# A change to a kernel

A Trainium2 kernel in raw Bass. Each change is traced through the code before it is run; then its result is given, and at the end why.

## The inputs

From the reference program:

~~~python
D_MODEL = 2048
BATCH = 1
SEQ = 256
DEPTH = 1
CHUNK = 64
N_META = 16
ATT_HEADS = 16
ATT_HEAD_DIM = 128
ATT_WIDTH = ATT_HEADS * ATT_HEAD_DIM
CONV_WIDTH = D_MODEL
CONV_GROUPS = 16
CONV_K = 3
Q_BLOCK = 128
EPS = 1e-6
_IN_SIZES = (ATT_WIDTH, ATT_WIDTH, ATT_WIDTH, ATT_HEADS, ATT_WIDTH,
             CONV_WIDTH, CONV_WIDTH, CONV_WIDTH, CONV_WIDTH, D_MODEL, D_MODEL)
N_IN = 4 * ATT_WIDTH + ATT_HEADS + 4 * CONV_WIDTH + 2 * D_MODEL
kernel_name = "fox_shortconv_gated_hybrid_block"
_drawn_inputs = setup_inputs
def setup_inputs(seed: int = 0) -> dict:
    key = jax.random.key(seed)
    ks = jax.random.split(key, 11)
    f32 = jnp.float32
    x = jax.random.normal(ks[0], (BATCH, SEQ, D_MODEL), f32)
    meta_tokens = jax.random.normal(ks[1], (N_META, D_MODEL), f32)
    norm_gain = 1.0 + 0.01 * jax.random.normal(ks[2], (DEPTH, D_MODEL), f32)
    w_in = jax.random.normal(ks[3], (DEPTH, D_MODEL, N_IN), f32) * D_MODEL ** -0.5
    b_f = (jnp.linspace(1.0, 6.0, ATT_HEADS, dtype=f32)[None, :]
           + 0.1 * jax.random.normal(ks[4], (DEPTH, ATT_HEADS), f32))
    conv_w = jax.random.normal(ks[5], (DEPTH, CONV_K, CONV_WIDTH), f32) * CONV_K ** -0.5
    w_att_o = jax.random.normal(ks[6], (DEPTH, ATT_WIDTH, D_MODEL), f32) * ATT_WIDTH ** -0.5
    w_conv_o = jax.random.normal(ks[7], (DEPTH, CONV_WIDTH, D_MODEL), f32) * CONV_WIDTH ** -0.5
    w_out = jax.random.normal(ks[8], (DEPTH, D_MODEL, D_MODEL), f32) * D_MODEL ** -0.5
    final_gain = 1.0 + 0.01 * jax.random.normal(ks[9], (D_MODEL,), f32)
    return {"x": x, "meta_tokens": meta_tokens, "norm_gain": norm_gain, "w_in": w_in,
            "b_f": b_f, "conv_w": conv_w, "w_att_o": w_att_o, "w_conv_o": w_conv_o,
            "w_out": w_out, "final_gain": final_gain}
def setup_inputs(seed=0):
    import zlib
    import numpy as np
    out = dict(_drawn_inputs(seed))
    spreads = {}
    factors = {}
    for name, (base, spread) in spreads.items():
        noise = np.random.default_rng([zlib.crc32(name.encode()), seed]).standard_normal(out[name].shape)
        drawn = base * np.exp(spread * noise) if base else spread * noise
        out[name] = __import__('jax').numpy.asarray(drawn.astype(out[name].dtype))
    for name, factor in factors.items():
        out[name] = (out[name] * factor).astype(out[name].dtype)
    return out
~~~

## The kernel

This version passes the check below. Parts that the changes do not touch are left out, as marked.

~~~python
from contextlib import ExitStack
import concourse.bass as bass
from concourse import mybir
F32 = mybir.dt.float32
F32R = mybir.dt.float32r
ALU = mybir.AluOpType
ACT = mybir.ActivationFunctionType
AX = mybir.AxisListType
P = 128
D = 2048
SEQ = 256
META = 16
TOK = META + SEQ
HEADS = 16
DH = 128
TAPS = 3
EPS = 1e-6
SCALE = DH ** -0.5
NEG = -1e30
KT = D // P
PAIRS = KT // 2
# ... lines 22 to 26 left out
UNIT = 1024
RAW, RING, LEAD = 4, 8, 5
UK = 4
PER = KT // UK
N_CONV, N_F, N_MERGE, N_ATT, N_OUT = 4 * PER, 2, 2 * PER, 4 * PER, 2 * KT
U_CONV = 0
U_F = U_CONV + N_CONV * PAIRS
U_MC = U_F + N_F
U_ATT = U_MC + N_MERGE * PAIRS
U_MA = U_ATT + N_ATT * PAIRS
U_OUT = U_MA + N_MERGE * PAIRS
UNITS = U_OUT + N_OUT
OUT_STEP = 8
OUT_K = OUT_STEP // 2
# ... lines 41 to 46 stand in the diff
FREE_B = FREE_A
FREE_C = {"conv": 1, "f": 1 + PAIRS, "att": 2 + PAIRS, "out": 2 + 3 * PAIRS}
FREE_E = {"conv": 1, "att": 1 + PAIRS, "out": 1 + 3 * PAIRS}
def hybrid_block(nc, x, meta_tokens, norm_gain, w_in, b_f, conv_w, w_att_o, w_conv_o, w_out,
                 final_gain, neg_c_dram, out):
    at, end = {}, {}
    base = (nc.sbuf_base + 31) // 32 * 32
# ... lines 54 to 66 left out
    def place(reg, name, shape, dtype=F32):
        t = nc.alloc_sbuf_tensor_at(name, shape, dtype, offset=at[reg])
        size = 4
        for s in shape[1:]:
            size *= s
        at[reg] += (size + 31) // 32 * 32
        assert at[reg] <= end[reg], name
        return t
    misc = lambda name, shape, dtype=F32: place("misc", name, shape, dtype)
    ident = misc("ident", [P, P])
    chan_rows = misc("chan_rows", [(TAPS + 1) * KT, P])
    chan = misc("chan", [P, TAPS + 1, KT])
    bf = misc("bf", [HEADS, 1])
    mask = misc("mask", [P, SC])
# ... lines 81 to 86 stand in the diff
    meta_sumsq = misc("meta_sumsq", [META, 1])
    y_sumsq = misc("y_sumsq", [P, 8])
    y_mean = misc("y_mean", [P, 8])
# ... lines 90 to 95 left out
    rden = misc("rden", [P, 2, 2])
# ... lines 97 to 100 left out
    x_nat = place("o", "x_nat", [P, 2, D])
    meta_nat = place("o", "meta_nat", [META, D])
    square = place("m", "square", [P, 2, D])
# ... lines 104 to 113 stand in the diff
    conv = [place("m", f"conv{j}", [P, 2, SEQ]) for j in range(TAPS)]
    conv_gated = place("m", "conv_gated", [P, 2, SEQ])
    at["m"] = m_at
# ... lines 117 to 125 left out
    neg_cb = place("m", "neg_cb", [P, 2, TOK])
    bias = place("m", "bias", [P, 2, SC])
    k_hi = place("m", "k_hi", [P, 2, TOK], F32R)
# ... lines 129 to 142 stand in the diff
    at["h"], at["o"], at["p"] = h_at, o_at, p_at
    x_res = place("h", "x_res", [P, 2, D])
    gain_b = place("h", "gain_b", [P, D])
# ... lines 146 to 149 left out
    with ExitStack() as ctx:
        ps = ctx.enter_context(nc.psum_tensor("ps", [P, 8, 512], F32))
        sem = lambda name: ctx.enter_context(nc.semaphore(name))
        x_landed = [[sem(f"x_landed{t}{c}") for c in range(2)] for t in range(2)]
# ... lines 154 to 159 left out
        w_split = sem("w_split")
        w_used = sem("w_used")
        free = {A: sem("free_a"), B: sem("free_b"), C: sem("free_c"), E: sem("free_e")}
        consts = sem("consts")
        ones_made = sem("ones_made")
        ss_act, ss_dve = sem("ss_act"), sem("ss_dve")
        var_done, rstd_done = sem("var_done"), sem("rstd_done")
        normed = [sem(f"normed{t}") for t in range(3)]
        chan_t, chan_done = sem("chan_t"), sem("chan_done")
        h_turned, h_rounded, h_split = sem("h_turned"), sem("h_rounded"), sem("h_split")
        conv_step, conv_sig = sem("conv_step"), sem("conv_sig")
# ... lines 171 to 176 stand in the diff
        att_step, z_exp = sem("att_step"), sem("z_exp")
        merge_step, m_rounded, m_split = sem("merge_step"), sem("m_rounded"), sem("m_split")
        y_ready = sem("y_ready")
        x_res_landed, gain_landed = sem("x_res_landed"), sem("gain_landed")
        y_added, y_ss, y_gained, y_var, y_rstd = (
            sem("y_added"), sem("y_ss"), sem("y_gained"), sem("y_var"), sem("y_rstd"))
# ... lines 183 to 190 stand in the diff
        Y_LAST = (1, 4)
        def h_bank(k):
            return 2 + k % 6
        def count(i, per, c):
            return c if i is None else i * per + c
        @block.sync
        def _(sp):
            def load(i, per, c, src, k=UK):
                sp.wait_ge(w_split, count(i, per, c + 1))
                dst = w_raw[:, c % RAW, :].rearrange("p (k n) -> p k n", k=k)
                sp.dma_start(dst, src).then_inc(w_landed[c % RAW], 16)
# ... lines 202 to 230 left out
            sp.wait_ge(w_used, RING + U_OUT)
            sp.dma_start(x_res[:], x.rearrange("(t p) d -> p t d", p=P)).then_inc(x_res_landed, 16)
            sp.dma_start(gain_b[:], final_gain.partition_broadcast(P)).then_inc(gain_landed, 16)
            for t in range(2):
                for side, n, cols in ((0, 2 * t + 1, slice(0, HALF)), (1, t + 1, slice(UNIT, D)),
                                      (0, 2 * t + 2, slice(HALF, UNIT))):
                    sp.wait_ge(y_scaled[side], n)
                    sp.dma_start(out[t * P:(t + 1) * P, cols], y[:, t, cols]).then_inc(stored, 16)
            sp.wait_ge(stored, 6 * 16)
        @block.gpsimd
        def _(pool):
# ... lines 242 to 250 stand in the diff
                                    compare_op=ALU.is_ge, fill=NEG, base=K0, channel_multiplier=1
                                    ).then_inc(consts, 1)
            for n, (t, rows) in enumerate(((2, META), (0, P), (1, P))):
# ... lines 254 to 258 left out
            with pool.Fori(0, PAIRS) as i:
                pool.wait_ge(bias_landed, i * 16 + 16)
                pool.wait_ge(free[C], i * 2 + FREE_C["att"])
# ... lines 262 to 270 left out
        def _(act):
            def round_unit(i, per, c):
                act.wait_ge(w_landed[c % RAW], count(i, per // RAW * 16, c // RAW * 16 + 16))
                act.wait_ge(w_used, count(i, per, c + 1))
                nc.scalar.copy(w_hi[:, c % RING, :], w_raw[:, c % RAW, :]).then_inc(w_rounded, 1)
            act.dma_start(meta_nat[:], meta_tokens).then_inc(meta_landed, 16)
            act.wait_ge(ones_made, 3)
            nc.scalar.activation(warm_up[:], minus_half[:], ACT.Square).then_inc(warm, 1)
            for t in range(2):
                for c in range(2):
                    cols = slice(c * D // 2, (c + 1) * D // 2)
                    act.wait_ge(x_landed[t][c], 16)
                    nc.scalar.activation(square[:, t, cols], x_nat[:, t, cols], ACT.Square,
                                         accum_out=sumsq[:, t, c:c + 1]).then_inc(ss_act, 1)
            round_unit(None, 0, 0)
# ... lines 286 to 292 stand in the diff
            for n in range(PER + 1, LEAD + 1):
                round_unit(None, 0, n)
            with act.Fori(0, PAIRS) as i:
                for j in range(1, N_CONV + 1):
                    round_unit(i, N_CONV, U_CONV + j + LEAD)
# ... lines 298 to 307 stand in the diff
            nc.scalar.activation(f_e[:], f_na[:], ACT.Exp).then_inc(f_act, 1)
            act.wait_ge(f_act, 1)
            nc.scalar.activation(f_l[:], f_e[:], ACT.Ln, bias=1.0).then_inc(f_act, 1)
            act.wait_ge(f_dve, 4)
            act.dma_start(neg_c_dram, neg_c[:]).then_inc(c_stored, 16)
            with act.Fori(0, PAIRS) as i:
# ... lines 314 to 322 stand in the diff
                    round_unit(i, N_ATT, U_ATT + j + LEAD)
                    if j == 2:
                        act.wait_ge(bias_made, count(i, 1, 1))
# ... lines 326 to 338 stand in the diff
                            for t, keys in enumerate((slice(0, K0), slice(K0, SC))):
                                last = nc.scalar.activation(probs[:, b, keys], probs[:, b, keys], ACT.Exp,
                                                            bias=nmax[:, b, t:t + 1],
                                                            accum_out=den[:, b, t:t + 1])
# ... lines 343 to 368 stand in the diff
                for j in range(RING):
                    round_unit(i, RING, U_OUT + 1 + LEAD + j)
            for n in range(UNITS - rest % RING, UNITS):
# ... lines 372 to 382 left out
        def _(dve):
            def split_unit(i, per, c):
# ... lines 385 to 390 stand in the diff
            nc.vector.tensor_tensor_reduce(out=square_meta[:], in0=meta_nat[:], in1=meta_nat[:], scale=1.0,
                                           scalar=0.0, op0=ALU.mult, op1=ALU.add,
                                           accum_out=meta_sumsq[:]).then_inc(ss_dve, 1)
            dve.wait_ge(ss_dve, 1)
            nc.vector.tensor_scalar(var[0:META, 2:3], meta_sumsq[:], 1.0 / D, EPS, ALU.mult,
                                    ALU.add).then_inc(var_done, 1)
# ... lines 397 to 399 left out
            for t in range(2):
# ... lines 401 to 407 left out
                for c in range(4):
                    cols = slice(c * D // 4, (c + 1) * D // 4)
# ... lines 410 to 415 left out
            dve.wait_ge(chan_done, 1)
            for k in range(KT):
# ... lines 418 to 425 stand in the diff
                dve.sem_inc(free[bank], 1)
            for n in range(KT // UK, LEAD + 1):
                split_unit(None, 0, n)
            with dve.Fori(0, PAIRS) as i:
                def step(n):
                    dve.wait_ge(conv_step, count(i, CONV_STEPS, n))
                for j in range(1, N_CONV + 1):
                    split_unit(i, N_CONV, U_CONV + j + LEAD)
                    if j == 2 * PER:
                        dve.wait_ge(w_used, count(i, N_CONV, RING + U_CONV + j))
                        dve.wait_ge(free[A], count(i, 1, FREE_A["conv"]))
# ... lines 437 to 439 left out
                        for tap in range(TAPS):
                            if tap > 0:
                                step(tap)
                            for b in range(2):
                                w = chan[:, tap, bass.ds(i * 2 + b, 1)]
                                shifted = cu[:, b, tap:tap + SEQ]
                                if tap == 0:
                                    last = nc.vector.tensor_scalar(conv[0][:, b, :], shifted, w, None, ALU.mult)
                                else:
                                    last = nc.vector.scalar_tensor_tensor(
                                        out=conv[tap][:, b, :], in0=shifted, scalar=w,
                                        in1=conv[tap - 1][:, b, :], op0=ALU.mult, op1=ALU.add)
# ... lines 452 to 469 stand in the diff
            dve.wait_ge(w_used, RING + U_F + N_F)
            dve.wait_ge(bf_landed, 16)
            nc.vector.tensor_scalar(f_x[:], ps[0:HEADS, C, 0:TOK], bf[:], None, ALU.add
                                    ).then_inc(free[C], 1)
            dve.wait_ge(free[C], FREE_C["f"] + 1)
# ... lines 475 to 480 left out
            nc.vector.tensor_tensor(f_nlog[:], f_l[:], f_mn[:], ALU.subtract).then_inc(f_dve, 1)
            dve.wait_ge(f_dve, 3)
            nc.vector.tensor_tensor_scan(out=neg_c[:], data0=f_one[:], data1=f_nlog[:], initial=0.0,
                                         op0=ALU.mult, op1=ALU.add).then_inc(f_dve, 1)
# ... lines 485 to 494 stand in the diff
                for j in range(1, N_ATT + 1):
                    split_unit(i, N_ATT, U_ATT + j + LEAD)
                    if j == PER:
                        dve.wait_ge(kq_rounded, count(i, 2, 1))
# ... lines 499 to 514 stand in the diff
                        dve.wait_ge(bias_made, count(i, 1, 2))
                        nc.vector.scalar_tensor_tensor(out=probs[:], in0=ps[:, C:C + 2, 0:SC], scalar=SCALE,
                                                       in1=bias[:], op0=ALU.mult, op1=ALU.add
                                                       ).then_inc(free[C], 1)
                        dve.wait_ge(free[C], count(i, 2, FREE_C["att"] + 1))
                        nc.vector.tensor_reduce(smax[:, :, 0], probs[:, :, 0:K0], AX.X, ALU.max)
                        nc.vector.tensor_reduce(smax[:, :, 1], probs[:, :, K0:SC], AX.X, ALU.max
                                                ).then_inc(att_step, 1)
                        step(1)
                        nc.vector.tensor_scalar(nmax[:], smax[:], -1.0, None, ALU.mult).then_inc(att_step, 1)
                    if j == 12:
                        dve.wait_ge(exp_done, count(i, 1, 1))
# ... lines 527 to 565 stand in the diff
                nc.vector.tensor_tensor(m_lo[:, bass.ds(i * 2, 2), :], prod2[:],
                                        m_hi[:, bass.ds(i * 2, 2), :].bitcast(F32), ALU.subtract
                                        ).then_inc(m_split, 1)
            rest = UNITS - (U_OUT + 1 + LEAD)
# ... lines 570 to 576 left out
            for n, (t, cols) in enumerate(Y_PIECES):
# ... lines 578 to 589 left out
                else:
                    dve.wait_ge(y_var, n)
                    last = nc.vector.scalar_tensor_tensor(out=y_mean[:, n:n + 1], in0=y_sumsq[:, n:n + 1],
                                                          scalar=1.0 / D, in1=y_mean[:, n - 1:n],
                                                          op0=ALU.mult, op1=ALU.add)
                last.then_inc(y_var, 1)
                if n in Y_LAST:
                    dve.wait_ge(y_gained, n + 1)
                    dve.wait_ge(y_rstd, t + 1)
                    nc.vector.tensor_scalar(y[:, t, UNIT:D], y_gain[:, t, UNIT:D], rstd[:, t:t + 1], None, ALU.mult
# ... lines 600 to 606 stand in the diff
                cols = part.stop - part.start
                for kk in range(k_in):
                    k = kt0 + kk
                    if before:
# ... lines 611 to 620 stand in the diff
                        after(k)
            def product(dst, a_hi, a_lo, b_hi, b_lo, start=True, stop=True):
# ... lines 623 to 628 stand in the diff
            rows = (TAPS + 1) * KT
            nc.tensor.transpose(ps[:, 0, 0:rows], chan_rows[:], ident[0:rows, 0:rows]).then_inc(chan_t, 1)
            pe.wait_ge(chan_done, 1)
            def turn(k):
# ... lines 633 to 638 left out
                for t in range(2):
                    if k % 4 == 0:
                        pe.wait_ge(normed[t], k // 4 + 1)
                    last = nc.tensor.transpose(ps[:, h_bank(k), META + t * P:META + (t + 1) * P],
                                               x_nat[:, t, ch], ident[:])
                last.then_inc(h_turned, 1)
            def conv_pair(i, first):
                for j in range(first, N_CONV):
                    bank = (A, B, C, E)[j // PER]
                    if j % PER == 0:
# ... lines 649 to 655 stand in the diff
                def before(k):
                    pe.wait_ge(h_split, k + 1)
# ... lines 658 to 687 stand in the diff
                                                  (slice(P, 2 * P), slice(0, TOK), slice(K0, SC))):
                                last = product(ps[:, C + b, dst], q_hi[:, b, qs], q_lo[:, b, qs],
                                               k_hi[:, b, keys], k_lo[:, b, keys])
                        last.then_inc(s_done, 1)
                    if j == 12:
# ... lines 693 to 729 stand in the diff
                    bank = (A, B)[j // PER]
                    if j % PER == 0:
# ... lines 732 to 739 stand in the diff
                last = product(ps[:, OUT_BANK[c] + 2 * t + q, :], m_hi[:, k, toks], m_lo[:, k, toks],
                               w_hi[:, slot, w], w_lo[:, slot, w], start=(k == 0), stop=(k == KT - 1))
                if k == KT - 1:
                    last.then_inc(y_ready, 1)
                return last
            for u in range(N_OUT - RING):
                k, c = u // OUT_STEP * OUT_K + u % OUT_K, u // OUT_K % 2
                if k == 0:
                    for bank, name in (((C, FREE_C), (E, FREE_E)), ((A, FREE_A), (B, FREE_B)))[c]:
                        pe.wait_ge(free[bank], name["out"])
# ... lines 750 to 786 left out
~~~

## The check

Each version is built for the chip and then run in the instruction-level simulator with its race detector on. The run must end, and the outputs must be finite and agree with the reference within bounds. A version can fail by a data race, a semaphore race, a deadlock, NaN or inf, wrong values, a read of memory that it has not written, or a refusal by the build. The simulator fills memory that was never written with NaN and refuses most reads of bytes that still belong to an earlier tile.

## Change 1, to the kernel above

~~~diff
--- before.py
+++ after.py
@@ -41,6 +41,8 @@
 HALF = 512
 K0 = META + P
 SC = K0 + TOK
+TAIL = 2 * META
+HI, LO = 0, 1
 OUT_BANK = (4, 0)
 A, B, C, E = 0, 2, 4, 6
 FREE_A = {"conv": 1, "mc": 1 + PAIRS, "att": 1 + 2 * PAIRS, "ma": 1 + 4 * PAIRS, "out": 1 + 5 * PAIRS}
@@ -81,6 +83,8 @@
     gate = misc("gate", [P, 2, SEQ])
     prod = misc("prod", [P, 2, SEQ])
     prod2 = misc("prod2", [P, 2, SEQ])
+    joined = misc("joined", [P, 2, SEQ])
+    tail_row = misc("tail_row", [2 * META, 2])
     sumsq = misc("sumsq", [P, 2, 2])
     sums = misc("sums", [P, 2])
     warm_up = misc("warm_up", [P, 4])
@@ -104,10 +108,8 @@
     p_at = at["p"]
     square_meta = place("p", "square_meta", [META, D])
     at["o"], at["m"], at["p"] = o_at, m_at, p_at
-    h_hi = place("h", "h_hi", [P, KT, TOK], F32R)
-    h_lo = place("h", "h_lo", [P, KT, TOK], F32R)
-    o_hi = place("o", "o_hi", [P, KT, SEQ], F32R)
-    o_lo = place("o", "o_lo", [P, KT, SEQ], F32R)
+    h = place("h", "h", [P, 2, KT, TOK], F32R)
+    o = place("o", "o", [P, 2, KT, SEQ], F32R)
     partial = place("p", "partial", [P, KT, SEQ])
     u_sb = place("m", "u_sb", [P, 2, CONV_TOK])
     cu = place("m", "cu", [P, 2, CONV_TOK])
@@ -129,14 +131,15 @@
     k_lo = place("m", "k_lo", [P, 2, TOK], F32R)
     q_hi = place("m", "q_hi", [P, 2, SEQ], F32R)
     q_lo = place("m", "q_lo", [P, 2, SEQ], F32R)
-    v_t = place("m", "v_t", [P, 2, TOK])
-    v_hi = place("m", "v_hi", [P, 2, 3 * P], F32R)
-    v_lo = place("m", "v_lo", [P, 2, 3 * P], F32R)
+    v_t = place("m", "v_t", [P, 2, 2 * P])
+    v_hi = place("m", "v_hi", [P, 2, 2 * P], F32R)
+    v_lo = place("m", "v_lo", [P, 2, 2 * P], F32R)
     probs = place("m", "probs", [P, 2, SC])
-    p_hi = place("m", "p_hi", [P, 2, 3 * P], F32R)
-    p_lo = place("m", "p_lo", [P, 2, 3 * P], F32R)
-    tail_hi = place("m", "tail_hi", [META, 2, 2 * META], F32R)
-    tail_lo = place("m", "tail_lo", [META, 2, 2 * META], F32R)
+    probs_t = place("m", "probs_t", [P, 2, 2, 3 * P], F32R)
+    v_tail_t = place("m", "v_tail_t", [P, 2, 2, META])
+    probs_tail = place("m", "probs_tail", [P, 2, 2, META])
+    v_tail = place("m", "v_tail", [3 * TAIL, 2, P], F32R)
+    p_tail = place("m", "p_tail", [3 * TAIL, 2, 2, META], F32R)
     at["m"] = m_at
     m_hi = place("m", "m_hi", [P, KT, SEQ], F32R)
     m_lo = place("m", "m_lo", [P, KT, SEQ], F32R)
@@ -171,6 +174,7 @@
         o_rounded, o_split = sem("o_rounded"), sem("o_split")
         f_dve, f_act, c_stored = sem("f_dve"), sem("f_act"), sem("c_stored")
         bias_landed, bias_made = sem("bias_landed"), sem("bias_made")
+        q_split, gate_ready, mc_step = sem("q_split"), sem("gate_ready"), sem("mc_step")
         kq_rounded, v_rounded, p_rounded = sem("kq_rounded"), sem("v_rounded"), sem("p_rounded")
         s_done, exp_done, v_turned, p_turned, pv_done = (
             sem("s_done"), sem("exp_done"), sem("v_turned"), sem("p_turned"), sem("pv_done"))
@@ -183,8 +187,9 @@
         y_scaled = [sem("y_scaled_left"), sem("y_scaled_right")]
         stored = sem("stored")
         block = ctx.enter_context(nc.Block())
-        CONV_STEPS = 4
-        ATT_STEPS = 6
+        CONV_STEPS = 6
+        ATT_STEPS = 9
+        MERGE_STEPS = 2
         Y_PIECES = [(0, slice(0, UNIT)), (0, slice(UNIT, D)),
                     (1, slice(0, UNIT)), (1, slice(UNIT, UNIT + HALF)), (1, slice(UNIT + HALF, D))]
         Y_READY = (2, 4, 6, 7, 8)
@@ -242,9 +247,14 @@
             nc.gpsimd.memset(ident[:], 1.0).then_inc(ones_made, 1)
             nc.gpsimd.memset(mask[:], 0.0).then_inc(ones_made, 1)
             nc.gpsimd.memset(minus_half[:], -0.5).then_inc(ones_made, 1)
-            pool.wait_ge(ones_made, 3)
+            nc.gpsimd.memset(tail_row[:], 1.0).then_inc(ones_made, 1)
+            pool.wait_ge(ones_made, 4)
             nc.gpsimd.affine_select(out=ident[:], in_=ident[:], pattern=[[-1, P]], compare_op=ALU.is_equal,
                                     fill=0.0, base=0, channel_multiplier=1).then_inc(consts, 1)
+            nc.gpsimd.affine_select(out=tail_row[:, 0:1], in_=tail_row[:, 0:1], pattern=[[1, 1]],
+                                    compare_op=ALU.is_ge, fill=0.0, base=META - 1, channel_multiplier=-1)
+            nc.gpsimd.affine_select(out=tail_row[:, 1:2], in_=tail_row[:, 1:2], pattern=[[1, 1]],
+                                    compare_op=ALU.is_ge, fill=0.0, base=-META, channel_multiplier=1)
             nc.gpsimd.affine_select(out=mask[:, 0:K0], in_=mask[:, 0:K0], pattern=[[-1, K0]],
                                     compare_op=ALU.is_ge, fill=NEG, base=META, channel_multiplier=1)
             nc.gpsimd.affine_select(out=mask[:, K0:SC], in_=mask[:, K0:SC], pattern=[[-1, TOK]],
@@ -286,7 +296,7 @@
             act.wait_ge(chan_done, 1)
             for k in range(KT):
                 act.wait_ge(h_turned, k + 1)
-                nc.scalar.activation(h_hi[:, k, :], ps[:, h_bank(k), 0:TOK], ACT.Copy,
+                nc.scalar.activation(h[:, HI, k, :], ps[:, h_bank(k), 0:TOK], ACT.Copy,
                                      scale=chan[:, TAPS, k:k + 1]).then_inc(h_rounded, 1)
                 if k % UK == UK - 1:
                     round_unit(None, 0, k // UK + 1)
@@ -298,10 +308,10 @@
                     if j == PER:
                         act.wait_ge(w_used, count(i, N_CONV, RING + U_CONV + j))
                         nc.scalar.copy(u_sb[:], ps[:, A:A + 2, 0:CONV_TOK]).then_inc(free[A], 1)
-                act.wait_ge(w_used, count(i, N_CONV, RING + U_CONV + N_CONV))
-                nc.scalar.activation(gate[:], ps[:, E:E + 2, 0:SEQ], ACT.Sigmoid).then_inc(conv_sig, 1)
-                act.wait_ge(conv_step, count(i, CONV_STEPS, 4))
-                nc.scalar.copy(o_hi[:, bass.ds(i * 2, 2), :], prod2[:]).then_inc(o_rounded, 1)
+                act.wait_ge(free[E], count(i, 1, FREE_E["conv"] + 1))
+                nc.scalar.activation(gate[:], joined[:], ACT.Sigmoid).then_inc(conv_sig, 1)
+                act.wait_ge(conv_step, count(i, CONV_STEPS, 6))
+                nc.scalar.copy(o[:, HI, bass.ds(i * 2, 2), :], prod2[:]).then_inc(o_rounded, 1)
             for j in range(1, N_F + 1):
                 round_unit(None, 0, U_F + j + LEAD)
             act.wait_ge(f_dve, 1)
@@ -314,9 +324,8 @@
                 for j in range(1, N_MERGE + 1):
                     round_unit(i, N_MERGE, U_MC + j + LEAD)
                     if j == PER:
-                        act.wait_ge(w_used, count(i, N_MERGE, RING + U_MC + j))
-                        act.wait_ge(free[B], count(i, 1, FREE_B["mc"]))
-                        nc.scalar.activation(gate[:], ps[:, A:A + 2, 0:SEQ], ACT.Sigmoid).then_inc(free[A], 1)
+                        act.wait_ge(free[A], count(i, 1, FREE_A["mc"] + 1))
+                        nc.scalar.activation(gate[:], prod[:], ACT.Sigmoid).then_inc(gate_ready, 1)
             act.wait_ge(c_stored, 16)
             with act.Fori(0, PAIRS) as i:
                 for j in range(1, N_ATT + 1):
@@ -326,13 +335,18 @@
                         act.dma_start(neg_cb[:], neg_c_dram[bass.ds(i * 2, 2), :].partition_broadcast(P)
                                       ).then_inc(bias_landed, 16)
                     if j in (PER, 2 * PER, 3 * PER):
-                        act.wait_ge(w_used, count(i, N_ATT, RING + U_ATT + j))
+                        if j == 2 * PER:
+                            act.wait_ge(free[B], count(i, 2, FREE_B["att"] + 1))
+                        else:
+                            act.wait_ge(w_used, count(i, N_ATT, RING + U_ATT + j))
                         if j == PER:
                             nc.scalar.copy(k_hi[:], ps[:, A:A + 2, 0:TOK]).then_inc(kq_rounded, 1)
                         elif j == 2 * PER:
-                            nc.scalar.copy(q_hi[:], ps[:, B:B + 2, 0:SEQ]).then_inc(kq_rounded, 1)
+                            nc.scalar.copy(q_hi[:], joined[:]).then_inc(kq_rounded, 1)
                         else:
-                            nc.scalar.copy(v_t[:], ps[:, A:A + 2, 0:TOK]).then_inc(free[A], 1)
+                            nc.scalar.copy(v_t[:], ps[:, A:A + 2, 0:2 * P])
+                            nc.scalar.copy(v_tail_t[:], ps[:, A:A + 2, META:TOK].rearrange(
+                                "p b (t n) -> p b t n", n=P)[:, :, :, P - META:P]).then_inc(free[A], 1)
                     if j == 11:
                         act.wait_ge(att_step, count(i, ATT_STEPS, 2))
                         for b in range(2):
@@ -343,26 +357,30 @@
                         last.then_inc(exp_done, 1)
                     if j == 14:
                         act.wait_ge(v_turned, count(i, 1, 1))
-                        nc.scalar.copy(v_hi[:, :, 0:2 * P], ps[:, E:E + 2, 0:2 * P])
-                        nc.scalar.copy(v_hi[0:META, :, 2 * P:3 * P], ps[0:META, E:E + 2, 2 * P:3 * P]
-                                       ).then_inc(v_rounded, 1)
+                        nc.scalar.copy(v_hi[:], ps[:, E:E + 2, 0:2 * P])
+                        for rows in (slice(0, TAIL), slice(TAIL, 2 * TAIL)):
+                            last = nc.scalar.copy(v_tail[rows, :, :], ps[0:TAIL, E:E + 2, 2 * P:3 * P])
+                        last.then_inc(v_rounded, 1)
                     if j == 15:
                         act.wait_ge(p_turned, count(i, 1, 1))
-                        nc.scalar.copy(p_hi[:], ps[:, C:C + 2, 0:3 * P])
-                        nc.scalar.copy(tail_hi[:], ps[0:META, C:C + 2, 3 * P:3 * P + 2 * META]
-                                       ).then_inc(p_rounded, 1)
-                act.wait_ge(w_used, count(i, N_ATT, RING + U_ATT + N_ATT))
-                nc.scalar.activation(gate[:], ps[:, B:B + 2, 0:SEQ], ACT.Exp, scale=-1.0).then_inc(z_exp, 1)
-                act.wait_ge(free[E], count(i, 2, FREE_E["att"] + 2))
-                nc.scalar.copy(o_hi[:, bass.ds(i * 2, 2), :], prod2[:]).then_inc(o_rounded, 1)
+                        nc.scalar.copy(probs_t[:, HI, :, :], ps[:, C:C + 2, 0:3 * P])
+                        for rows in (slice(0, TAIL), slice(2 * TAIL, 3 * TAIL)):
+                            for t in range(2):
+                                last = nc.scalar.activation(p_tail[rows, :, t, :],
+                                                            ps[0:TAIL, C:C + 2, 3 * P:3 * P + META],
+                                                            ACT.Copy, scale=tail_row[:, t:t + 1])
+                        last.then_inc(p_rounded, 1)
+                act.wait_ge(free[B], count(i, 2, FREE_B["att"] + 2))
+                nc.scalar.activation(gate[:], joined[:], ACT.Exp, scale=-1.0).then_inc(z_exp, 1)
+                act.wait_ge(att_step, count(i, ATT_STEPS, ATT_STEPS))
+                nc.scalar.copy(o[:, HI, bass.ds(i * 2, 2), :], prod2[:]).then_inc(o_rounded, 1)
             with act.Fori(0, PAIRS) as i:
                 for j in range(1, N_MERGE + 1):
                     round_unit(i, N_MERGE, U_MA + j + LEAD)
                     if j == PER:
-                        act.wait_ge(w_used, count(i, N_MERGE, RING + U_MA + j))
-                        act.wait_ge(free[B], count(i, 1, FREE_B["ma"]))
-                        nc.scalar.activation(gate[:], ps[:, A:A + 2, 0:SEQ], ACT.Sigmoid).then_inc(free[A], 1)
-                act.wait_ge(merge_step, count(i, 1, 1))
+                        act.wait_ge(free[A], count(i, 1, FREE_A["ma"] + 1))
+                        nc.scalar.activation(gate[:], prod[:], ACT.Sigmoid).then_inc(gate_ready, 1)
+                act.wait_ge(merge_step, count(i, MERGE_STEPS, 2))
                 nc.scalar.copy(m_hi[:, bass.ds(i * 2, 2), :], prod2[:]).then_inc(m_rounded, 1)
             rest = UNITS - (U_OUT + 1 + LEAD)
             with act.Fori(0, rest // RING) as i:
@@ -385,6 +403,9 @@
                 dve.wait_ge(w_rounded, count(i, per, c + 1))
                 nc.vector.tensor_tensor(w_lo[:, c % RING, :], w_raw[:, c % RAW, :],
                                         w_hi[:, c % RING, :].bitcast(F32), ALU.subtract).then_inc(w_split, 1)
+            def join(bank, dst):
+                nc.vector.tensor_reduce(dst[:], ps[:, bank:bank + 2, :].rearrange("p b (s n) -> p b n s", n=SEQ),
+                                        AX.X, ALU.add).then_inc(free[bank], 1)
             dve.sem_inc(w_split, RAW)
             dve.sem_inc(w_used, RING)
             dve.wait_ge(meta_landed, 16)
@@ -418,8 +439,8 @@
                 if k % 4 == 0:
                     split_unit(None, 0, k // 4)
                 dve.wait_ge(h_rounded, k + 1)
-                nc.vector.scalar_tensor_tensor(out=h_lo[:, k, :], in0=ps[:, h_bank(k), 0:TOK],
-                                               scalar=chan[:, TAPS, k:k + 1], in1=h_hi[:, k, :].bitcast(F32),
+                nc.vector.scalar_tensor_tensor(out=h[:, LO, k, :], in0=ps[:, h_bank(k), 0:TOK],
+                                               scalar=chan[:, TAPS, k:k + 1], in1=h[:, HI, k, :].bitcast(F32),
                                                op0=ALU.mult, op1=ALU.subtract).then_inc(h_split, 1)
             dve.wait_ge(h_split, KT)
             for bank in (A, B, C, E):
@@ -452,18 +473,22 @@
                             last.then_inc(conv_step, 1)
                     if j == 3 * PER:
                         dve.wait_ge(w_used, count(i, N_CONV, RING + U_CONV + j))
+                        join(C, joined)
+                        dve.wait_ge(free[C], count(i, 1, FREE_C["conv"] + 1))
                         step(3)
-                        nc.vector.tensor_tensor(conv_gated[:], ps[:, C:C + 2, 0:SEQ], conv[TAPS - 1][:], ALU.mult
-                                                ).then_inc(free[C], 1)
+                        nc.vector.tensor_tensor(conv_gated[:], joined[:], conv[TAPS - 1][:], ALU.mult
+                                                ).then_inc(conv_step, 1)
+                dve.wait_ge(w_used, count(i, N_CONV, RING + U_CONV + N_CONV))
+                step(4)
+                join(E, joined)
+                dve.wait_ge(free[E], count(i, 1, FREE_E["conv"] + 1))
                 dve.wait_ge(conv_sig, count(i, 1, 1))
-                nc.vector.tensor_tensor(prod[:], ps[:, E:E + 2, 0:SEQ], gate[:], ALU.mult
-                                        ).then_inc(free[E], 1)
-                dve.wait_ge(free[C], count(i, 1, FREE_C["conv"] + 1))
-                dve.wait_ge(free[E], count(i, 1, FREE_E["conv"] + 1))
+                nc.vector.tensor_tensor(prod[:], joined[:], gate[:], ALU.mult).then_inc(conv_step, 1)
+                step(5)
                 nc.vector.tensor_tensor(prod2[:], prod[:], conv_gated[:], ALU.mult).then_inc(conv_step, 1)
                 dve.wait_ge(o_rounded, count(i, 1, 1))
-                nc.vector.tensor_tensor(o_lo[:, bass.ds(i * 2, 2), :], prod2[:],
-                                        o_hi[:, bass.ds(i * 2, 2), :].bitcast(F32), ALU.subtract
+                nc.vector.tensor_tensor(o[:, LO, bass.ds(i * 2, 2), :], prod2[:],
+                                        o[:, HI, bass.ds(i * 2, 2), :].bitcast(F32), ALU.subtract
                                         ).then_inc(o_split, 1)
             for j in range(1, N_F + 1):
                 split_unit(None, 0, U_F + j + LEAD)
@@ -485,10 +510,15 @@
             with dve.Fori(0, PAIRS) as i:
                 for j in range(1, N_MERGE + 1):
                     split_unit(i, N_MERGE, U_MC + j + LEAD)
+                    if j == PER:
+                        dve.wait_ge(w_used, count(i, N_MERGE, RING + U_MC + j))
+                        join(A, prod)
                 dve.wait_ge(w_used, count(i, N_MERGE, RING + U_MC + N_MERGE))
-                dve.wait_ge(free[A], count(i, 1, FREE_A["mc"] + 1))
-                nc.vector.tensor_tensor(partial[:, bass.ds(i * 2, 2), :], ps[:, B:B + 2, 0:SEQ], gate[:], ALU.mult
-                                        ).then_inc(free[B], 1)
+                dve.wait_ge(gate_ready, count(i, 1, 1))
+                join(B, joined)
+                dve.wait_ge(free[B], count(i, 1, FREE_B["mc"] + 1))
+                nc.vector.tensor_tensor(partial[:, bass.ds(i * 2, 2), :], joined[:], gate[:], ALU.mult
+                                        ).then_inc(mc_step, 1)
             with dve.Fori(0, PAIRS) as i:
                 def step(n):
                     dve.wait_ge(att_step, count(i, ATT_STEPS, n))
@@ -499,16 +529,17 @@
                         nc.vector.tensor_tensor(k_lo[:], ps[:, A:A + 2, 0:TOK], k_hi[:].bitcast(F32), ALU.subtract
                                                 ).then_inc(free[A], 1)
                     if j == 2 * PER:
+                        dve.wait_ge(w_used, count(i, N_ATT, RING + U_ATT + j))
+                        join(B, joined)
+                        dve.wait_ge(free[B], count(i, 2, FREE_B["att"] + 1))
                         dve.wait_ge(kq_rounded, count(i, 2, 2))
-                        nc.vector.tensor_tensor(q_lo[:], ps[:, B:B + 2, 0:SEQ], q_hi[:].bitcast(F32), ALU.subtract
-                                                ).then_inc(free[B], 1)
+                        nc.vector.tensor_tensor(q_lo[:], joined[:], q_hi[:].bitcast(F32), ALU.subtract
+                                                ).then_inc(q_split, 1)
                     if j == 14:
                         dve.wait_ge(v_rounded, count(i, 1, 1))
-                        nc.vector.tensor_tensor(v_lo[:, :, 0:2 * P], ps[:, E:E + 2, 0:2 * P],
-                                                v_hi[:, :, 0:2 * P].bitcast(F32), ALU.subtract)
-                        rest = slice(2 * P, 3 * P)
-                        nc.vector.tensor_tensor(v_lo[0:META, :, rest], ps[0:META, E:E + 2, rest],
-                                                v_hi[0:META, :, rest].bitcast(F32), ALU.subtract
+                        nc.vector.tensor_tensor(v_lo[:], ps[:, E:E + 2, 0:2 * P], v_hi[:].bitcast(F32), ALU.subtract)
+                        nc.vector.tensor_tensor(v_tail[2 * TAIL:3 * TAIL, :, :], ps[0:TAIL, E:E + 2, 2 * P:3 * P],
+                                                v_tail[0:TAIL, :, :].bitcast(F32), ALU.subtract
                                                 ).then_inc(free[E], 1)
                     if j == 10:
                         dve.wait_ge(s_done, count(i, 1, 1))
@@ -527,39 +558,58 @@
                         nc.vector.reciprocal(rden[:], den[:]).then_inc(att_step, 1)
                         step(3)
                         for b in range(2):
+                            for t, stop in enumerate((K0, SC)):
+                                last = nc.vector.tensor_scalar(probs_tail[:, b, t, :],
+                                                               probs[:, b, stop - META:stop],
+                                                               rden[:, b, t:t + 1], None, ALU.mult)
+                        last.then_inc(att_step, 1)
+                        step(4)
+                        for b in range(2):
                             for t, keys in enumerate((slice(0, K0), slice(K0, SC))):
                                 last = nc.vector.tensor_scalar(probs[:, b, keys], probs[:, b, keys],
                                                                rden[:, b, t:t + 1], None, ALU.mult)
                         last.then_inc(att_step, 1)
                     if j == 15:
                         dve.wait_ge(p_rounded, count(i, 1, 1))
-                        nc.vector.tensor_tensor(p_lo[:], ps[:, C:C + 2, 0:3 * P], p_hi[:].bitcast(F32),
-                                                ALU.subtract)
-                        nc.vector.tensor_tensor(tail_lo[:], ps[0:META, C:C + 2, 3 * P:3 * P + 2 * META],
-                                                tail_hi[:].bitcast(F32), ALU.subtract).then_inc(free[C], 1)
+                        nc.vector.tensor_tensor(probs_t[:, LO, :, :], ps[:, C:C + 2, 0:3 * P],
+                                                probs_t[:, HI, :, :].bitcast(F32), ALU.subtract)
+                        for t in range(2):
+                            last = nc.vector.scalar_tensor_tensor(
+                                out=p_tail[TAIL:2 * TAIL, :, t, :], in0=ps[0:TAIL, C:C + 2, 3 * P:3 * P + META],
+                                scalar=tail_row[:, t:t + 1], in1=p_tail[0:TAIL, :, t, :].bitcast(F32),
+                                op0=ALU.mult, op1=ALU.subtract)
+                        last.then_inc(free[C], 1)
+                dve.wait_ge(w_used, count(i, N_ATT, RING + U_ATT + N_ATT))
+                join(B, joined)
                 dve.wait_ge(z_exp, count(i, 1, 1))
                 nc.vector.tensor_scalar(prod[:], gate[:], 1.0, None, ALU.add).then_inc(att_step, 1)
-                step(5)
+                step(6)
                 nc.vector.reciprocal(prod2[:], prod[:]).then_inc(att_step, 1)
-                step(6)
-                nc.vector.tensor_tensor(prod[:], ps[:, B:B + 2, 0:SEQ], prod2[:], ALU.mult
-                                        ).then_inc(free[B], 1)
+                step(7)
                 dve.wait_ge(free[B], count(i, 2, FREE_B["att"] + 2))
+                nc.vector.tensor_tensor(prod[:], joined[:], prod2[:], ALU.mult).then_inc(att_step, 1)
                 dve.wait_ge(pv_done, count(i, 1, 1))
-                nc.vector.tensor_tensor(prod2[:], ps[:, E:E + 2, 0:SEQ], prod[:], ALU.mult
-                                        ).then_inc(free[E], 1)
+                step(8)
+                join(E, joined)
+                dve.wait_ge(free[E], count(i, 2, FREE_E["att"] + 2))
+                nc.vector.tensor_tensor(prod2[:], joined[:], prod[:], ALU.mult).then_inc(att_step, 1)
                 dve.wait_ge(o_rounded, count(i, 1, PAIRS + 1))
-                nc.vector.tensor_tensor(o_lo[:, bass.ds(i * 2, 2), :], prod2[:],
-                                        o_hi[:, bass.ds(i * 2, 2), :].bitcast(F32), ALU.subtract
+                nc.vector.tensor_tensor(o[:, LO, bass.ds(i * 2, 2), :], prod2[:],
+                                        o[:, HI, bass.ds(i * 2, 2), :].bitcast(F32), ALU.subtract
                                         ).then_inc(o_split, 1)
+            dve.wait_ge(mc_step, PAIRS)
             with dve.Fori(0, PAIRS) as i:
                 for j in range(1, N_MERGE + 1):
                     split_unit(i, N_MERGE, U_MA + j + LEAD)
+                    if j == PER:
+                        dve.wait_ge(w_used, count(i, N_MERGE, RING + U_MA + j))
+                        join(A, prod)
                 dve.wait_ge(w_used, count(i, N_MERGE, RING + U_MA + N_MERGE))
-                dve.wait_ge(free[A], count(i, 1, FREE_A["ma"] + 1))
-                nc.vector.tensor_tensor(prod[:], ps[:, B:B + 2, 0:SEQ], gate[:], ALU.mult
-                                        ).then_inc(free[B], 1)
+                dve.wait_ge(gate_ready, count(i, 1, PAIRS + 1))
+                join(B, joined)
                 dve.wait_ge(free[B], count(i, 1, FREE_B["ma"] + 1))
+                nc.vector.tensor_tensor(prod[:], joined[:], gate[:], ALU.mult).then_inc(merge_step, 1)
+                dve.wait_ge(merge_step, count(i, MERGE_STEPS, 1))
                 nc.vector.tensor_tensor(prod2[:], prod[:], partial[:, bass.ds(i * 2, 2), :], ALU.add
                                         ).then_inc(merge_step, 1)
                 dve.wait_ge(m_rounded, count(i, 1, 1))
@@ -600,7 +650,7 @@
                                             ).then_inc(y_scaled[1], 1)
         @block.tensor
         def _(pe):
-            def project(i, per, c, bank, rhs_hi, rhs_lo, part, kt0, blocks=2, k_in=UK,
+            def project(i, per, c, bank, src, part, kt0, blocks=2, k_in=UK,
                         before=None, after=None):
                 pe.wait_ge(w_split, count(i, per, RAW + c + 1))
                 width = UNIT // k_in
@@ -611,10 +661,13 @@
                         before(k)
                     for b in range(blocks):
                         w = slice(kk * width + b * P, kk * width + (b + 1) * P)
-                        dst = ps[:, bank + b, 0:cols]
                         hi, lo = w_hi[:, c % RING, w], w_lo[:, c % RING, w]
-                        last = product(dst, hi, lo, rhs_hi[:, k, part], rhs_lo[:, k, part],
-                                       start=(k == 0), stop=(k == KT - 1))
+                        if cols == SEQ:
+                            last = wide_product(halves(bank + b), hi, lo, src[:, :, k, part],
+                                                start=(k == 0), stop=(k == KT - 1))
+                        else:
+                            last = product(ps[:, bank + b, 0:cols], hi, lo, src[:, HI, k, part],
+                                           src[:, LO, k, part], start=(k == 0), stop=(k == KT - 1))
                         if kk == k_in - 1 and b == blocks - 1:
                             last.then_inc(w_used, 1)
                     if after:
@@ -623,6 +676,13 @@
                 nc.tensor.matmul(dst, a_hi, b_hi, start=start, stop=False)
                 nc.tensor.matmul(dst, a_hi, b_lo, start=False, stop=False)
                 return nc.tensor.matmul(dst, a_lo, b_hi, start=False, stop=stop)
+            def halves(bank):
+                return ps[:, bank, :].rearrange("p (s n) -> p s n", n=SEQ)
+            def tails(ap):
+                return ap.rearrange("p (t n) -> p t n", n=P)[:, :, P - META:P]
+            def wide_product(dst, a_hi, a_lo, b, start=True, stop=True):
+                nc.tensor.matmul(dst, a_hi, b, start=start, stop=False)
+                return nc.tensor.matmul(dst[:, HI, :], a_lo, b[:, HI, :], start=False, stop=stop)
             ALL, REAL, CONV = slice(0, TOK), slice(META, TOK), slice(META - TAPS + 1, TOK)
             pe.wait_ge(consts, 1)
             pe.wait_ge(rows_landed, 32)
@@ -649,7 +709,7 @@
                         name = {A: FREE_A, B: FREE_B, C: FREE_C, E: FREE_E}[bank]
                         pe.wait_ge(free[bank], count(i, 1, name["conv"]))
                     part = CONV if j < 2 * PER else REAL
-                    project(i, N_CONV, U_CONV + j, bank, h_hi, h_lo, part, j % PER * UK)
+                    project(i, N_CONV, U_CONV + j, bank, h, part, j % PER * UK)
             for k in range(6):
                 turn(k)
             for j in range(PER):
@@ -658,30 +718,30 @@
                 def after(k):
                     if k + 6 < KT:
                         turn(k + 6)
-                project(None, 0, U_CONV + j, A, h_hi, h_lo, CONV, j * UK, before=before, after=after)
+                project(None, 0, U_CONV + j, A, h, CONV, j * UK, before=before, after=after)
             conv_pair(None, PER)
             with pe.Fori(1, PAIRS) as i:
                 conv_pair(i, 0)
             pe.wait_ge(free[C], FREE_C["f"])
             for j in range(N_F):
-                project(None, 0, U_F + j, C, h_hi, h_lo, ALL, j * 8, blocks=1, k_in=8)
+                project(None, 0, U_F + j, C, h, ALL, j * 8, blocks=1, k_in=8)
             pe.wait_ge(o_split, PAIRS)
             with pe.Fori(0, PAIRS) as i:
                 for j in range(N_MERGE):
                     bank = (A, B)[j // PER]
                     if j % PER == 0:
                         pe.wait_ge(free[bank], count(i, 1, FREE_A["mc"]))
-                    src_hi, src_lo, part = (h_hi, h_lo, REAL) if j < PER else (o_hi, o_lo, slice(0, SEQ))
-                    project(i, N_MERGE, U_MC + j, bank, src_hi, src_lo, part, j % PER * UK)
+                    src, part = (h, REAL) if j < PER else (o, slice(0, SEQ))
+                    project(i, N_MERGE, U_MC + j, bank, src, part, j % PER * UK)
             with pe.Fori(0, PAIRS) as i:
                 for j in range(N_ATT):
                     bank = (A, B)[j // PER % 2]
                     if j % PER == 0:
                         pe.wait_ge(free[bank], count(i, 2, FREE_A["att"] + j // (2 * PER)))
                     part = REAL if j // PER in (1, 3) else ALL
-                    project(i, N_ATT, U_ATT + j, bank, h_hi, h_lo, part, j % PER * UK)
+                    project(i, N_ATT, U_ATT + j, bank, h, part, j % PER * UK)
                     if j == 9:
-                        pe.wait_ge(free[B], count(i, 2, FREE_B["att"] + 1))
+                        pe.wait_ge(q_split, count(i, 1, 1))
                         pe.wait_ge(free[C], count(i, 2, FREE_C["att"]))
                         for b in range(2):
                             for qs, keys, dst in ((slice(0, P), slice(0, K0), slice(0, K0)),
@@ -693,37 +753,32 @@
                         pe.wait_ge(free[A], count(i, 2, FREE_A["att"] + 2))
                         pe.wait_ge(free[E], count(i, 2, FREE_E["att"]))
                         for b in range(2):
-                            for t in range(3):
-                                toks = slice(t * P, min((t + 1) * P, TOK))
-                                last = nc.tensor.transpose(ps[0:toks.stop - toks.start, E + b, t * P:(t + 1) * P],
-                                                           v_t[:, b, toks], ident[:])
+                            for t in range(2):
+                                toks = slice(t * P, (t + 1) * P)
+                                nc.tensor.transpose(ps[:, E + b, toks], v_t[:, b, toks], ident[:])
+                            last = nc.tensor.transpose(ps[0:TAIL, E + b, 2 * P:3 * P],
+                                                       v_tail_t[:, b, :, :], ident[:])
                         last.then_inc(v_turned, 1)
                     if j == 13:
-                        pe.wait_ge(att_step, count(i, ATT_STEPS, 4))
+                        pe.wait_ge(att_step, count(i, ATT_STEPS, 5))
                         pe.wait_ge(free[C], count(i, 2, FREE_C["att"] + 1))
                         for b in range(2):
                             nc.tensor.transpose(ps[:, C + b, 0:P], probs[:, b, 0:P], ident[:])
                             nc.tensor.transpose(ps[:, C + b, P:2 * P], probs[:, b, K0:K0 + P], ident[:])
                             nc.tensor.transpose(ps[:, C + b, 2 * P:3 * P], probs[:, b, K0 + P:K0 + 2 * P], ident[:])
-                            for t, keys in enumerate((slice(P, K0), slice(SC - META, SC))):
-                                tail = slice(3 * P + t * META, 3 * P + (t + 1) * META)
-                                last = nc.tensor.matmul(ps[0:META, C + b, tail], probs[:, b, keys],
-                                                        ident[:, P - META:P], start=True, stop=True)
+                            last = nc.tensor.matmul(ps[0:TAIL, C + b, 3 * P:3 * P + META],
+                                                    probs_tail[:, b, :, :],
+                                                    ident[:, P - META:P], start=True, stop=True)
                         last.then_inc(p_turned, 1)
                 pe.wait_ge(free[C], count(i, 2, FREE_C["att"] + 2))
                 pe.wait_ge(free[E], count(i, 2, FREE_E["att"] + 1))
                 for b in range(2):
-                    o = ps[:, E + b, 0:SEQ]
-                    product(o, v_hi[:, b, 0:P], v_lo[:, b, 0:P], p_hi[:, b, 0:2 * P], p_lo[:, b, 0:2 * P],
-                            stop=False)
-                    first, second = slice(0, META), slice(META, 2 * META)
-                    product(o[:, P - META:P], v_hi[0:META, b, P:2 * P], v_lo[0:META, b, P:2 * P],
-                            tail_hi[:, b, first], tail_lo[:, b, first], start=False, stop=False)
-                    product(o[:, P:2 * P], v_hi[:, b, P:2 * P], v_lo[:, b, P:2 * P],
-                            p_hi[:, b, 2 * P:3 * P], p_lo[:, b, 2 * P:3 * P], start=False, stop=False)
-                    last = product(o[:, 2 * P - META:2 * P], v_hi[0:META, b, 2 * P:3 * P],
-                                   v_lo[0:META, b, 2 * P:3 * P], tail_hi[:, b, second], tail_lo[:, b, second],
-                                   start=False)
+                    o_t = halves(E + b)
+                    wide_product(o_t, v_hi[:, b, 0:P], v_lo[:, b, 0:P], probs_t[:, :, b, 0:2 * P], stop=False)
+                    wide_product(o_t[:, :, P:2 * P], v_hi[:, b, P:2 * P], v_lo[:, b, P:2 * P],
+                                 probs_t[:, :, b, 2 * P:3 * P], start=False, stop=False)
+                    last = nc.tensor.matmul(tails(o_t[:, HI, :]), v_tail[:, b, :], p_tail[:, b, :, :],
+                                            start=False, stop=True)
                 last.then_inc(pv_done, 1)
             with pe.Fori(0, PAIRS) as i:
                 for j in range(N_MERGE):
@@ -732,8 +787,8 @@
                         pe.wait_ge(free[bank], count(i, 1, FREE_A["ma"]))
                     if j == PER:
                         pe.wait_ge(o_split, 2 * PAIRS)
-                    src_hi, src_lo, part = (h_hi, h_lo, REAL) if j < PER else (o_hi, o_lo, slice(0, SEQ))
-                    project(i, N_MERGE, U_MA + j, bank, src_hi, src_lo, part, j % PER * UK)
+                    src, part = (h, REAL) if j < PER else (o, slice(0, SEQ))
+                    project(i, N_MERGE, U_MA + j, bank, src, part, j % PER * UK)
             def out_product(u, t, q):
                 k, c = u // OUT_STEP * OUT_K + u % OUT_K, u // OUT_K % 2
                 toks, w, slot = slice(t * P, (t + 1) * P), slice(q * HALF, (q + 1) * HALF), (U_OUT + u) % RING
~~~

### Trace

1. The hunks in order.
   - Constants TAIL=32, HI and LO.
   - New `joined` [P,2,256] and `tail_row` [32,2] in misc.
   - `h` and `o` merge the hi/lo pairs.
   - Region "m" gets new `v_t`, `v_hi`, `v_lo`, `probs_t`, `v_tail_t`, `probs_tail`, `v_tail` and `p_tail`.
   - New semaphores `q_split`, `gate_ready`, `mc_step`; CONV_STEPS 6, ATT_STEPS 9, MERGE_STEPS 2.
   - Pool builds `tail_row`.
   - ACT reads `joined` or `prod` instead of PSUM for gates and q, and writes the tails.
   - DVE gets `join`, new steps and tail lows.
   - PE gets `wide_product`, `halves`, `tails`, one 96-row tail matmul, and merged sources.

2. Space. `h` is 2·16·272·4 = 34816 B and `o` 32768 B, the same as the old pairs. In "m" the removed tiles were 2176+6144+6144+512 = 14976 B. The new ones are 2048+4096+6144+256+256+1024+256 = 14080 B, which is smaller. Misc grows by 2048+32 B. Its end stands in left-out lines, so the total cannot be formed.

3. `wide_product`. `cols == SEQ` holds for REAL (272-16=256) and `slice(0, SEQ)`; CONV is 258 and ALL is 272, so u, cu, k, v and f stay narrow. The first matmul moves [P,2,256], 512 columns, one full bank. The second adds a_lo·b_hi into columns 0..255. Start at k=0 covers all 512 columns, so the LO half is always set before accumulation. The sum of halves is hi·hi+lo·hi+hi·lo, the three old terms. `join` reads exactly banks bank and bank+1, all 512 columns, with one PSUM input on VectorE, which the Trainium skill's PSUM page allows. Each reader of a wide bank (C, E in conv; A, B in merges; q, z, attention E) now goes through `join`. None reads only 0:SEQ any more.

4. Conv steps. Taps give 1, 2, 3; `conv_gated` gives 4, `prod` 5, `prod2` 6. Could `join(E, joined)` overwrite `joined` under `conv_gated`? `step(4)` precedes it. ACT waits `FREE_E["conv"] + 1`, pair 0: 2, which is initial 1 plus the join. DVE then waits `conv_sig` before consuming gate. ACT waits 6, 12, ..., 48 before copying `prod2`. `free[C]` and `free[E]` still rise once per pair, so "f" = 9 is kept.

5. Merge mc. `join(A, prod)` raises `free[A]`; ACT waits `FREE_A["mc"] + 1` = 10 at pair 0, matching 1+8+1. ACT raises `gate_ready` to 1; DVE waits 1, joins B, waits `FREE_B["mc"] + 1`, multiplies.
   - Does ACT overwrite gate while the previous mult reads it, now that its `free[B]` wait is gone? At pair 1 ACT waits for `join(A, prod)` of pair 1, which DVE issues after that mult. VectorE is strict FIFO per the Trainium skill, and that join's increment comes behind it. This closes.
   - Does the next join overwrite `prod` while ACT reads it? DVE already passed `gate_ready`.
   - Does the next `join(B, joined)` hit the mult's read? Both are VectorE, the read ahead of the write in a strict FIFO.
   - `partial` is guarded by `dve.wait_ge(mc_step, PAIRS)`.
   - No cycle appears: ACT blocks at j=4 after rounding unit 4, which is all DVE needs to reach the join.

6. Attention q. At j=8 DVE waits `w_used`, joins B, waits `free[B]` = 18 (pair 0: 1+16+1); ACT waits the same, copies `q_hi`, and raises `kq_rounded` to 2. DVE writes `q_lo` and raises `q_split` to 1, which PE waits for at j=9. PE's z projection at j=12 needs `free[B]` ≥ 18. The second join makes 19, so two per pair, and "ma" = 33 holds.

7. Attention steps: smax 1, nmax 2, rden 3, probs_tail 4, probs 5, gate+1 6, reciprocal 7, product 8, `prod2` 9. PE waits 5, covering both `probs` and `probs_tail`. `step(4)` keeps the in-place scale behind the tail reads. `step(8)` keeps `join(E, joined)` behind the z product's read. ACT's read of `joined` for z is closed by `z_exp`. ACT's `prod2` copy waits i·9+9. `free[E]` rises by the v evacuation and the join: 10, 11 in pair 0, and "out" = 25 after eight pairs.

8. Tail meaning. `v_tail_t` takes tokens 16+112..143 = 128..143 and 256..271, and `probs_tail` takes 128..143 and 400..415 of the score row. The second pair is block-1 keys 256..271, so they match. Its matmul has K=128, M=32, N=16, giving rows (t,n) for queries 112..127. `tail_row` column 0 keeps 15-p ≥ 0, rows 0..15; column 1 keeps p-16 ≥ 0, rows 16..31. Hence p_tail is block-diagonal in t. Row groups pair v_hi·p_hi, v_hi·p_lo, v_lo·p_hi. The output `tails` is columns 112..127 and 240..255 of HI, in each block the only queries that see that block's tail keys. Block 1 also takes keys 128..255 from the second wide product; block 0's keys 0..127 come from the first.

9. Are all 96 rows written before PE reads? `v_tail`: ACT 0:32 and 32:64, DVE 64:96. `p_tail`: ACT 0:32 and 64:96, DVE 32:64. DVE waits `v_rounded` and `p_rounded`, then raises `free[E]` and `free[C]`; PE waits `FREE_E["att"] + 1` and `FREE_C["att"] + 2`. Start partitions 0, 32, 64 with 32 rows each are quadrant aligned, and the two-input VectorE forms take one PSUM and one SBUF tensor, both at partition 0, with the pointer scalar at 0 too. PSUM rows 0:32 at columns 384:400 and 256:384 are written by the M=32 matmul and transpose.

10. `tail_row` order. Its selects carry no increment. Pool's later `bias_made` reaches DVE, then att_step, PE's `p_turned`, and ACT, so pair 0 reads finished values. Memsets are covered by `ones_made` 4, and the selects stay on the same partitions. ACT's `wait_ge(ones_made, 3)` still means the first three memsets, the fourth coming behind them on one queue.

11. Reuse in the next pair. `v_tail`, `p_tail`, `probs_t` are rewritten by ACT only after it waited for step 9, which lies behind `pv_done`. `probs_tail` is behind `p_rounded`, hence `p_turned`. `v_t` is behind `v_turned`.

12. Merge ma. `gate_ready` waits 9..16, continuing mc's 8. `merge_step` gives 2 per pair; DVE waits 2i+1, ACT 2i+2. ACT has read `prod` before the mult overwrites it, through `gate_ready`.

13. Weighing: no fault was met. The riskiest new access is the 96-row tail matmul over rows from two engines, closed by `last.then_inc(free[C], 1)` and the PE waits on `free[C]` and `free[E]`. The residual doubt is the unseen end of misc and builder checks on three-dimensional transpose operands. The forecast is a pass.

Verdict before the run: it passes the check (chance of passing: 83 in 100).

### Result

The version passed the check.

## Why change 1 passed

A near version failed with a data race:

~~~text
RaceCondition: Single-core race (core 0)
WRITE(probs_105) without proper synchronization with prior op READ(probs_105) which is DVE instruction #388, but this WRITE is only synchronized with DVE instructions through #387.
Prior Instruction I-1677 : DVE TensorScalarPtr wait:S[att_step]>=R[DVE_tmp_1674] out=[dt.float32@probs_tail_108_set:[[64, 128], [1, 16]]] in=[dt.float32@probs_105_set+128:[[832, 128], [1, 16]], dt.float32@rden_71_set:[[4, 128], [1, 1]]] op0=AluOpType.mult reverse0=False op1=AluOpType.bypass reverse1=False apply_transpose=False is_tensor_scalar_addr=False is_scalar_tensor_tensor=False is_tensor_tensor_scan=False negate_second_output=False 
[cut]
~~~

From that version to this one (the hunks that bear on the fault; 3 others are left out):

~~~diff
--- before.py
+++ after.py
@@ -559,8 +559,12 @@
                         step(3)
                         for b in range(2):
+                            for t, stop in enumerate((K0, SC)):
+                                last = nc.vector.tensor_scalar(probs_tail[:, b, t, :],
+                                                               probs[:, b, stop - META:stop],
+                                                               rden[:, b, t:t + 1], None, ALU.mult)
+                        last.then_inc(att_step, 1)
+                        step(4)
+                        for b in range(2):
                             for t, keys in enumerate((slice(0, K0), slice(K0, SC))):
-                                nc.vector.tensor_scalar(probs_tail[:, b, t, :],
-                                                        probs[:, b, keys.stop - META:keys.stop],
-                                                        rden[:, b, t:t + 1], None, ALU.mult)
                                 last = nc.vector.tensor_scalar(probs[:, b, keys], probs[:, b, keys],
                                                                rden[:, b, t:t + 1], None, ALU.mult)
~~~

The place most easily broken is attention at `j == 12`. `probs_tail` copies `probs[:, b, stop - META:stop]`, scaled, before `probs` is scaled in place over the same columns. Here all four tail reads come first, the last raises `att_step`, and `step(4)` holds the in-place writes until that increment has arrived.

The near version interleaved them: each `probs_tail` read was followed directly by the in-place write, with no wait between. Its message names the read, I-1677, `out` `probs_tail_108`, `in` `probs_105_set+128`. Offset 128 is K0 - META = 144 - 16, so this is b = 0, t = 0. The WRITE is not printed as an instruction, but is very likely the following in-place `tensor_scalar` over columns 0 to 143. It was synchronized only through #387 while the read is #388.

The deciding rule comes from the message: for the race detector, VectorE queue order alone does not order a write after an earlier read of the same bytes. The Trainium skill's VectorE page says the DRAIN does not make a same-engine read-after-write safe, and states no rule for a write after a read, so harm from the near version on a chip is not run and unclear.

The merged row layout also holds: `tail_row` masks the two tails, and three 32-row groups carry the hi and lo terms.

The trace in hindsight. Step 7 decided it: "`step(4)` keeps the in-place scale behind the tail reads."

Step 5 closes the reuse of `joined` on "the read ahead of the write in a strict FIFO"; the message shows queue order does not suffice for the race detector. What orders it is `dve.wait_ge(gate_ready, count(i, 1, 1))`: ACT raises it only after the next `join(A, prod)`, which follows the multiplication.

Step 5 also says "after rounding unit 4"; at j = 4 the unit is U_MC + 4 + LEAD, that is U_MC + 9.

Step 10 rests on left-out Pool lines for where `bias_made` is raised. The pass settles the open doubts about the misc space and the three-dimensional transpose operands, for the build and the simulator.

To carry over. When an in-place update is placed after a new read of the same tile on VectorE, look for a semaphore wait between the read and the write; queue order did not satisfy the race detector here.
